# A change to a kernel

A Trainium2 kernel in raw Bass. Each change is traced through the code before it is run; then its result is given, and at the end why.

## The inputs

From the reference program:

~~~python
D_MODEL = 1024
BATCH = 1
SEQ = 512
DEPTH = 2
N_MEM = 256
EPS = 1e-6
SC_WIDTH = D_MODEL // 2
SC_GROUPS = 8
CONV_K = 3
POOL_WIDTH = D_MODEL // 2
POOL_WINDOWS = (2, 4, 8, 16)
POOL_GROUP = POOL_WIDTH // len(POOL_WINDOWS)
EVEN_IN = 3 * SC_WIDTH + POOL_WIDTH
EVEN_MIX = SC_WIDTH + POOL_WIDTH
ML_HEADS = 4
ML_HEAD_DIM = 128
ML_WIDTH = ML_HEADS * ML_HEAD_DIM
ML_CHUNK = 64
MLA_HEADS = 8
QK_NOPE = 64
QK_ROPE = 32
V_DIM = 64
Q_LORA = 384
KV_LORA = 256
MLA_WIDTH = MLA_HEADS * V_DIM
Q_BLOCK = 128
ROPE_THETA = 10000.0
ODD_SIZES = (ML_WIDTH, ML_WIDTH, ML_WIDTH, ML_WIDTH, 2 * ML_HEADS, Q_LORA, KV_LORA, QK_ROPE)
ODD_SPLIT = tuple(int(v) for v in np.cumsum(ODD_SIZES)[:-1])
ODD_IN = sum(ODD_SIZES)
ODD_MIX = ML_WIDTH + MLA_WIDTH
XA_HEADS = 4
XA_HEAD_DIM = 128
XA_WIDTH = XA_HEADS * XA_HEAD_DIM
FFN_HIDDEN = ((8 * D_MODEL + 3 * 256 - 1) // (3 * 256)) * 256
N_EVEN = (DEPTH + 1) // 2
N_ODD = DEPTH // 2
D_MIX = D_MODEL
N_DIRS = 2
DN_HEADS = 4
DN_DK = 128
def setup_inputs(seed=0):
    out = dict(first_inputs(seed))
    for name, value in second_inputs(seed + 1).items():
        if name != "x":
            out[name + "_2"] = value
    return out
def setup_inputs(seed=0):
    import zlib
    import numpy as np
    out = dict(_drawn_inputs(seed))
    spreads = {}
    factors = {'norm_xattn_g': 4.639,
     'mem_norm_g': 3.179,
     'od_q_norm_g': 8.0,
     'od_kv_norm_g': 6.548,
     'ffn1_norm_2': 3.444,
     'dn_norm_2': 19.439,
     'hy_f_freq_2': 8.0,
     'hy_norm_2': 13.217,
     'ffn2_norm_2': 5.882,
     'final_norm_2': 8.42}
    for name, (base, spread) in spreads.items():
        noise = np.random.default_rng([zlib.crc32(name.encode()), seed]).standard_normal(out[name].shape)
        drawn = base * np.exp(spread * noise) if base else spread * noise
        out[name] = __import__('jax').numpy.asarray(drawn.astype(out[name].dtype))
    for name, factor in factors.items():
        out[name] = (out[name] * factor).astype(out[name].dtype)
    return out
~~~

## The kernel

This version passes the check below. Parts that the changes do not touch are left out, as marked.

~~~python
from contextlib import ExitStack
import numpy as np
import concourse.bass as bass
from concourse import mybir
ALU = mybir.AluOpType
ACT = mybir.ActivationFunctionType
AX = mybir.AxisListType
F32 = mybir.dt.float32
F32R = mybir.dt.float32r
P = 128
S = 512
TC = S // P
D = 1024
KD = D // P
# ... lines 15 to 21 left out
NEG = -1e30
# ... lines 23 to 37 left out
        self.nb, self.kc, self.upb, self.bpu = nb, kc, upb, bpu
        self.layer, self.step = layer, step
# ... lines 40 to 45 left out
def linear(name, nblocks, kc, upb=1, bpu=1, out="fm", **kw):
# ... lines 47 to 96 left out
    for st in stages:
        st.plain = plain
        st.late = st.kind == "norm" and st.src == "X"
        st.own, st.early = st.n, 0
        if st.kind in ("norm", "rms"):
# ... lines 102 to 106 left out
        st.opens = st.kind == "linear" and prev is not None and prev.late
# ... lines 108 to 111 left out
        elif st.kind not in ("silu_qk", "rope", "net", "prep"):
            scaled = False
        prev = st
        st.next_unit = u
        st.u0, st.b0, st.h0, st.nrm, st.ffn, st.sq0 = u, b, h, norms, ffns, squares
        st.nth = seen.get(st.kind, 0)
# ... lines 118 to 137 left out
    for n, st in enumerate(hyenas):
        st.nrm_hy = n
    for st in stages:
        st.n_blocks = b
        st.last = st.kind == "linear" and st.u0 + st.nu == u
    return stages, u
def unit_fm(w, cols, ks):
    part = w[:, cols].reshape(-1, P, len(cols))[ks]
    part = part.transpose(1, 0, 2).reshape(P, -1)
    return np.pad(part, ((0, 0), (0, TILES * P - part.shape[1])))
def units_plain(w, kc=None):
    kc = w.shape[0] // P
# ... lines 150 to 163 left out
    for st in stages:
# ... lines 165 to 230 left out
    at, out = 0, {}
# ... lines 232 to 250 left out
    out, at = {}, 0
# ... lines 252 to 281 left out
    at, where = 0, {}
# ... lines 283 to 311 left out
def const_columns():
    ident = np.eye(P, dtype=np.float32)
# ... lines 314 to 317 left out
    mask = np.where(idx[None, :] > idx[:, None], NEG, 0.0)
# ... lines 319 to 327 left out
    parts = {"ident": ident, "invcnt": invcnt.reshape(P, -1), "mask": mask, "tri": tri, "rot": rot, "freq": freq[idx % half][:, None]}
    at, where = 0, {}
# ... lines 330 to 333 left out
def build(nc, wall, xT, memT, params, consts, pos, poolw, params2, consts2, feats, decays, mats, filters, out):
# ... lines 335 to 340 left out
    with ctx:
# ... lines 342 to 358 left out
        def sem(name):
            return ctx.enter_context(nc.semaphore(name))
        X = place("X", [P, KD, S])
# ... lines 362 to 372 left out
        CON = place("CON", [P, n_const])
# ... lines 374 to 388 left out
        EV_YA = put("EV_YA", [P, 4, S])
# ... lines 390 to 404 left out
        OZ = put("OZ", [P, 18, S])
        MV = put("MV", [P, TC, S])
        QM = put("QM", [96, 8, S])
        KM = put("KM", [96, 8, S])
        VM = put("VM", [P, TC, S])
        MPT = OZ[:, 12:17, :].rearrange("p a b -> p (a b)")
        QR = put("QR", [P, 2, S])
        MP = place("MP", [P, TC, S], at=put.at[0] - 4 * 2 * S)
        MS = place("MS", [P, 3, TC], at=put.at[0] + 4 * 2 * S)
# ... lines 414 to 429 left out
        DEST = {"XQ": XQ, "OZ": OZ, "MV": MV, "QM": QM, "KM": KM, "VM": VM, "QR": QR}
        ident = CON[:, ccol["ident"][0]:ccol["ident"][0] + P]
        mask = CON[:, ccol["mask"][0]:ccol["mask"][0] + P]
# ... lines 433 to 435 left out
        ident4 = ident.unsqueeze(1).to_broadcast([P, TC, P])
# ... lines 437 to 439 left out
        ACC = ctx.enter_context(nc.psum_tensor("ACC", [P, 4, S], F32))
        MIX = ctx.enter_context(nc.psum_tensor("MIX", [P, 4, S], F32))
# ... lines 442 to 450 left out
        t_ready = sem("t_ready")
        h_hi = sem("h_hi")
        h_ready = sem("h_ready")
# ... lines 454 to 481 left out
        out_done = sem("out_done")
        pos_landed = sem("pos_landed")
        angle_ready = sem("angle_ready")
        rope_tables = sem("rope_tables")
        rotated = sem("rotated")
        rope_done = sem("rope_done")
# ... lines 488 to 493 stand in the diff
        ma_copied = sem("ma_copied")
        ma_out = sem("ma_out")
        ml_turned = sem("ml_turned")
        ml_abs = sem("ml_abs")
        ml_log = sem("ml_log")
        ml_ls = sem("ml_ls")
# ... lines 500 to 598 left out
                self.eng, self.sem, self.n = eng, s, 0
            def __call__(self, ins):
                self.n = self.n + 1
                ins.then_inc(self.sem, 1)
                self.eng.wait_ge(self.sem, self.n)
        def in_period(st, i):
            per = 2 * st.bpu
# ... lines 606 to 611 stand in the diff
        pcol2, n_par2 = param2_columns()
        ccol2, cvals2 = const2_columns()
        PAR2 = place("PAR2", [P, n_par2], at=mem_at)
        CON2 = place("CON2", [P, cvals2.shape[1]], at=mem_at + (4 * n_par2 + 31) // 32 * 32)
        assert 4 * (n_par2 + cvals2.shape[1]) + 32 < 4 * KD * M_MEM
        negs = CON2[:, ccol2["negs"][0]:ccol2["negs"][0] + 2 * P].rearrange("p (d n) -> p d n", d=2)
# ... lines 618 to 671 left out
        for n, (at, w) in pcol2.items():
            pcol[n] = (at, w)
        COFF = [0, 512, 1024, 896]
        block = ctx.enter_context(nc.Block())
        @block.sync
        def _(sp):
            sp.dma_start(X[:], xT).then_inc(x_landed, 16)
# ... lines 679 to 718 left out
            sp.dma_start(out, X[:]).then_inc(out_done, 16)
# ... lines 720 to 768 left out
        def _(pe):
# ... lines 770 to 773 left out
            def pe_linear(st):
# ... lines 775 to 777 left out
                def period(i):
                    upp = 2 * st.upb
                    bpp = 2 * st.bpu
                    for j in in_period(st, i):
                        b = i * bpp + (st.b0 + j)
                        pair = (st.b0 + j) % 2
# ... lines 784 to 787 left out
                        for q in range(st.upb):
# ... lines 789 to 794 left out
                            if first_block and not tcs:
                                for k in ks:
                                    pe.wait_ge(h_ready, st.hin + k + 1)
                                    for m in range(2):
                                        c0 = (t0 + 2 * k + m) * P
                                        last = three(ACC[:, 2 * pair + m, :], WH[slot][:, c0:c0 + P], WL[slot][:, c0:c0 + P],
                                                     HH[:, k, :], HL[:, k, :], k == 0, k == st.kc - 1)
                            elif tcs:
                                for tc in range(tcs):
                                    if second_block and tc == 2:
                                        late_scale(st.norm)
                                    for k in ks:
                                        if tc == 0 and not st.whole:
                                            pe.wait_ge(h_ready, st.hin + k + 1)
                                        o = ACC[:, 2 * pair:2 * pair + 2, :].rearrange("p a (b n) -> p (a b) n", b=2)[:, tc]
# ... lines 810 to 813 left out
                            else:
                                for m in range(1 if st.half and isinstance(i, int) and i * bpp + j == st.nb - 1 else 2):
                                    if second_block and m == 1:
                                        late_scale(st.norm)
                                    for k in ks:
# ... lines 819 to 823 left out
                                        last = three(ACC[:, 2 * pair + m, 0:width],
# ... lines 825 to 873 left out
            def pe_xattn(st):
                o = st.nth * XH
                def scores(h):
                    if h == 0:
                        pe.wait_ge(block_done, st.b0)
                    if h >= 2:
                        pe.wait_ge(xs_exp, o + h - 1)
                    for tc in range(TC):
                        dst = ACC[:, 2 * (h % 2):2 * (h % 2) + 2, :].rearrange("p a (b n) -> p (a b) n", b=2)[:, tc]
                        mm = pe.matmul(dst, XQ[:, h, tc * P:tc * P + P], XK[:, h, :], start=True, stop=True)
                    mm.then_inc(xs_scores, 1)
                def turn(h):
                    pe.wait_ge(xs_probs, o + h + 1)
                    if h >= 1:
                        pe.wait_ge(xs_copied, o + h)
                    for mc in range(MC):
                        for tc in range(TC):
                            mm = pe.transpose(MIX[:, mc, tc * P:tc * P + P],
                                              XP[:, h % 2, tc, mc * P:mc * P + P], ident)
                    mm.then_inc(xs_turned, 1)
                def output(h):
                    pe.wait_ge(xs_copied, o + h + 1)
                    if h >= 2:
                        pe.wait_ge(t_ready, st.h0 + h - 1)
                    for mc in range(MC):
                        mm = pe.matmul(MIX[:, 2 + h % 2, :], XV[:, mc, h * P:h * P + P], XPT[:, h % 2, mc, :],
                                       start=(mc == 0), stop=(mc == MC - 1))
                    mm.then_inc(xs_out, 1)
# ... lines 902 to 908 left out
                output(XH - 1)
            def pe_prep(st):
                L = st.layer
                if st.step == 2:
# ... lines 913 to 919 left out
                    for tc in range(TC):
                        mm = pe.transpose(MIX[:, 3, 16 * tc:16 * tc + 16], DZ[0:16, 4, tc * P:tc * P + P], ident[0:16, 0:16])
# ... lines 922 to 936 left out
            def pe_delta(st):
# ... lines 938 to 941 left out
                def sums_of_g(h):
                    to = ACC[:, 0:2] if h % 2 == 0 else MIX[:, 2:4]
# ... lines 944 to 946 left out
                    for d in range(2):
                        for c in range(TC):
                            mm = pe.matmul(to[:, d, c * P:c * P + P], g8[:, c, 4 * d + h:4 * d + h + 1].to_broadcast([P, P]),
                                           tri if d == 0 else triT, start=True, stop=True)
                    mm.then_inc(dn_gb, 1)
                def products(h):
                    if h:
                        pe.wait_ge(dn_at, 4 * L + h)
                    for c in range(TC):
                        cs = slice(c * P, c * P + P)
                        mm = pe.matmul(ACC[:, 2 + c // 2, 256 * (c % 2):256 * (c % 2) + 256], DQ[:, 4 + h, cs],
                                       DQ[:, h:h + 5:4, cs], start=True, stop=True)
                    mm.then_inc(dn_kq, 1)
                def turn(h):
                    if h == 0:
                        pe.wait_ge(silu_done, 2 * L + 2)
                    else:
                        pe.wait_ge(dn_kv, 4 * L + h)
                    for c in range(TC):
                        pe.transpose(MIX[:, 0, c * P:c * P + P], DQ[:, 4 + h, c * P:c * P + P], ident)
                        mm = pe.transpose(MIX[:, 1, c * P:c * P + P], DQ[:, 8 + h, c * P:c * P + P], ident)
                    mm.then_inc(dn_tok, 1)
                def left(p, a, lev):
# ... lines 970 to 977 left out
                    for d in range(2):
                        for c in range(TC):
                            mm = pe.matmul(ACC[:, 2 * a + d, c * P:c * P + P], DT[:, h, d, c, :], XI[:, d, TC * h + c, :], start=True, stop=True)
                    mm.then_inc(dn_y, 1)
                def right(p, a, lev):
                    h = 2 * p + a
                    pe.wait_ge(dn_yc, 8 * L + 4 * p + 2 * lev + a + 1)
                    if lev == 0:
                        for d in range(2):
                            for c in range(TC):
                                mm = pe.matmul(ACC[:, 2 * a + d, c * P:c * P + P], XIT[:, d, TC * h + c, :], YS[:, a, d, c, :], start=True, stop=True)
                        mm.then_inc(dn_t, 1)
                def right_turned(p, a, lev):
# ... lines 991 to 993 left out
                    for d in range(2):
                        for c in range(TC):
                            mm = pe.matmul(ACC[:, 2 * a + d, c * P:c * P + P], YS[:, a, d, c, :], XIT[:, d, TC * h + c, :], start=True, stop=True)
                    mm.then_inc(dn_t, 1)
                def keys_solved(p, a):
# ... lines 999 to 1001 left out
                    for d in range(2):
                        for c in range(TC):
                            mm = pe.matmul(ACC[:, 2 * a + d, c * P:c * P + P], KG[:, a, d, c, :], XIT[:, d, TC * h + c, :], start=True, stop=True)
# ... lines 1005 to 1034 left out
                def output(p, s):
                    at = (s, TC - 1 - s)
                    if p and s == 0:
                        pe.wait_ge(dn_oc, 4 * L + 2)
                    if s:
                        for d in range(2):
                            for a in range(2):
                                h, b, cs = 2 * p + a, 2 * d + a, slice(at[d] * P, at[d] * P + P)
                                qe = E1[:, h, cs] if d == 0 else DQ[:, h, cs]
                                pe.matmul(MIX[:, 2 + a, cs], ST[:, (s - 1) % 2, b, :], qe, start=False, stop=False, skip_group_check=True)
                    pe.wait_ge(dn_ub, 8 * L + 4 * p + s + 1)
                    for d in range(2):
                        for a in range(2):
                            h, b, cs = 2 * p + a, 2 * d + a, slice(at[d] * P, at[d] * P + P)
                            mm = pe.matmul(MIX[:, 2 + a, cs], UB[:, b, :], AT[:, h, d, at[d], :], start=(s == 0 and d == 0),
                                           stop=(s == TC - 1), skip_group_check=True)
                    if s == TC - 1:
                        mm.then_inc(dn_o, 1)
                sums_of_g(0)
                sums_of_g(1)
                turn(0)
                products(0)
                sums_of_g(2)
                turn(1)
                products(1)
                sums_of_g(3)
                turn(2)
                products(2)
                turn(3)
# ... lines 1064 to 1082 left out
                output(0, 0)
# ... lines 1084 to 1087 left out
                output(0, 1)
# ... lines 1089 to 1093 left out
                output(0, 2)
# ... lines 1095 to 1098 left out
                output(0, 3)
# ... lines 1100 to 1103 left out
                for s in range(TC):
# ... lines 1105 to 1107 left out
                    output(1, s)
# ... lines 1109 to 1132 left out
            def pe_hyena(st):
# ... lines 1134 to 1136 left out
                def spectrum(n, a, b):
                    for fc, bank in ((0, ACC), (1, MIX)):
# ... lines 1139 to 1144 left out
                for o in range(2):
                    n = 2 * L + o
                    pe.wait_ge(hy_wo, 16 * (n + 1))
                    for q in range(4):
# ... lines 1149 to 1153 left out
                        for back in range(2):
                            first = 1 - back + p + 2 * P * kc
                            mm = pe.matmul(ACC[:, 2 * (q % 2) + back, :], HD[:, first:first + 2 * P - 1:2],
# ... lines 1157 to 1164 left out
                    for q in range(4):
                        p, kc = q // 2, q % 2
                        for m in range(4):
                            first = p + 2 * P * kc
                            mm = pe.transpose(ACC[:, q, m * P:m * P + P], HY[:, m, first:first + 2 * P - 1:2], ident)
# ... lines 1170 to 1181 left out
                            if fc:
                                mm.then_inc(hy_y, 1)
            def pe_mla(st):
                pe.wait_ge(block_done, st.b0)
                for m in range(2):
                    pe.matmul(MIX[:, m, :], rot, QR[:, m, :], start=True, stop=True).then_inc(rotated, 1)
# ... lines 1188 to 1213 stand in the diff
                    for kc in range(TC):
                        mm = pe.matmul(MIX[rows, 3, kc * P:S], VM[:, kc, 64 * h:64 * h + 64],
                                       MPT[:, 1280 * (h % 2) + COFF[kc]:1280 * (h % 2) + COFF[kc] + S - kc * P],
# ... lines 1217 to 1227 stand in the diff
                mm.then_inc(ml_turned, 1)
                pe.wait_ge(ml_ls, 1)
                for j in range(TC):
                    for i in range(j + 1):
                        mm = pe.matmul(MIX[:, 1, 4 * j:4 * j + 4], tri if i == j else ONES[:], LL[:, i, :],
                                       start=(i == 0), stop=(i == j))
                mm.then_inc(ml_f, 1)
                pe.wait_ge(ml_af, 1)
                for tc in range(TC):
                    pe.transpose(MIX[0:4, 2, tc * P:tc * P + P], LA[:, tc, :], ident)
                    mm = pe.transpose(MIX[0:4, 3, tc * P:tc * P + P], LF[:, tc, :], ident)
                mm.then_inc(ml_rows, 1)
                pe.wait_ge(ml_rowsm, 1)
                for tc in range(TC):
                    mm = pe.transpose(MIX[:, 0, 4 * tc:4 * tc + 4], LR[:, 3, tc * P:tc * P + P], ident[0:4, 0:4])
                mm.then_inc(ml_mcol, 1)
                pe.wait_ge(ml_em, 1)
                def head(h):
                    if h:
                        pe.wait_ge(ml_decay, h)
                    pe.matmul(MIX[:, 0, :], ident[0:4, h:h + 1].to_broadcast([4, P]), LR[:, 2, :], start=True, stop=True)
                    pe.matmul(MIX[:, 1, :], ident[0:4, h:h + 1].to_broadcast([4, P]), LR[:, 2, :], start=True, stop=False)
                    pe.matmul(MIX[:, 1, :], mask, ident4, start=False, stop=True).then_inc(ml_bcast, 1)
                    if h:
                        pe.wait_ge(ml_sw, h)
                    for kc in range(TC):
                        a, n = COFF[kc], S - kc * P
                        mm = pe.matmul(ACC[:, a // S, a % S:a % S + n], OZ[:, 4 + h, kc * P:kc * P + P],
                                       OZ[:, h, kc * P:S], start=True, stop=True)
                    mm.then_inc(ml_scores, 1)
                def sums(h):
                    pe.wait_ge(ml_sw, h + 1)
                    for tc in range(TC):
                        for kc in range(tc + 1):
                            a = COFF[kc] + (tc - kc) * P
# ... lines 1263 to 1266 left out
                    for kc in range(TC):
                        mm = pe.matmul(MIX[:, 3, kc * P:S], MV[:, kc, h * P:h * P + P],
                                       LW[:, h % 2, COFF[kc]:COFF[kc] + S - kc * P], start=(kc == 0), stop=(kc == TC - 1),
# ... lines 1270 to 1297 left out
        def _(act):
            step = Steps(act, act_step)
            def split_hi(n, add, i):
# ... lines 1301 to 1305 left out
                act.activation(WH[n % 2][:], RAW[n % 2][:], ACT.Copy).then_inc(w_hi, 1)
            def act_linear(st):
                def period(i):
                    for j in in_period(st, i):
                        b = i * (2 * st.bpu) + (st.b0 + j)
                        pair = (st.b0 + j) % 2
# ... lines 1312 to 1318 left out
                        if st.feeds and b < st.b0 + st.nb - 1:
                            c = 2 * (b - st.b0)
                            if st.feeds.early:
                                act.wait_ge(unit_done, st.u0)
                                hi_chunks(st.feeds.h0, range(c + 2), first=c)
# ... lines 1324 to 1329 left out
                        if st.out in ("conv5", "conv3"):
                            act.wait_ge(block_done, b + 1)
                            for m in range(2):
                                ch = i * 4 + (2 * (st.first + j) + m)
                                dst = DEST[st.dest][:, bass.ds(ch, 1), :].rearrange("p a n -> p (a n)")
                                if st.out == "conv5":
                                    a = act.activation(dst, CVT[:, j, m, :], ACT.Copy,
                                                       scale=PAR2[:, bass.ds(ch + (pcol[f"conv5{st.layer}"][0] + 24), 1)])
                                else:
                                    a = act.activation(dst, CVT[:, j, m, :], ACT.Identity,
                                                       scale=PAR2[:, bass.ds(ch + (pcol[f"conv3{st.layer}"][0] + 12), 1)],
                                                       bias=PAR2[:, bass.ds(ch + pcol[f"conv3b{st.layer}"][0], 1)])
                            a.then_inc(cv_center, 1)
                        if st.out == "even" and j == 0:
# ... lines 1344 to 1346 left out
                            act.activation(EV_GC[:], ACC[:, 2 * pair, :], ACT.Copy).then_inc(ev_gc, 1)
                periods(act, st, period)
            def hi_chunks(h0, dests, width=S, first=0):
                for c, d in list(enumerate(dests))[first:]:
                    act.wait_ge(t_ready, h0 + c + 1)
                    act.activation(HH[:, d, 0:width], T[:, (h0 + c) % 2, 0:width], ACT.Copy).then_inc(h_hi, 1)
            def square(st, c):
                if st.sq0 + c >= 2:
                    act.wait_ge(sq_used, st.sq0 + c - 1)
                src = {"X": X, "Z": OZ, "HY": HY}[st.src]
# ... lines 1357 to 1370 left out
            def act_root(st):
                act.wait_ge(sq_used, st.sq0 + st.n)
                act.activation(RN[:, 0, :], MIX[:, 0, 0:TC], ACT.Sqrt, bias=EPSC[:], scale=1.0 / (P * st.n)).then_inc(root_ready, 1)
            def act_norm(st):
                if not st.late:
                    act_squares(st)
                    act_root(st)
                    hi_chunks(st.h0, range(st.d0, st.d0 + st.n))
# ... lines 1379 to 1383 left out
                hi_chunks(st.h0, range(st.n), first=st.early)
# ... lines 1385 to 1391 left out
            def act_even(st):
                hi_chunks(st.h0, range(8))
            def act_xattn(st):
                o = st.nth * XH
                for h in range(XH):
# ... lines 1397 to 1399 left out
                    for tc in range(TC):
                        src = ACC[:, 2 * (h % 2):2 * (h % 2) + 2, :].rearrange("p a (b n) -> p (a b) n", b=2)[:, tc]
                        a = act.activation(XP[:, h % 2, tc, :], src, ACT.Exp, bias=XS[:, h % 2, 0, tc:tc + 1],
# ... lines 1403 to 1406 left out
                    if h >= 2:
                        hi_chunks(st.h0 + h - 2, [h - 2])
                copy_turned(st, XH - 1)
                hi_chunks(st.h0 + XH - 2, [XH - 2, XH - 1])
            def copy_turned(st, h):
# ... lines 1412 to 1415 left out
                act.activation(XPT[:, h % 2, :, :], MIX[:, 0:2, :], ACT.Copy).then_inc(xs_copied, 1)
            def act_mem(st):
                if st.nth == 0:
                    act_mem_norm(st)
                hi_chunks(st.h0, range(KD), M_MEM)
            def act_mem_norm(st):
# ... lines 1422 to 1428 left out
                act.activation(RN[:, 0, 0:MC], MIX[:, 0, 0:MC], ACT.Sqrt, bias=EPSC[:], scale=1.0 / D).then_inc(mem_root, 1)
# ... lines 1430 to 1434 left out
            def act_prep(st):
# ... lines 1436 to 1444 left out
                if st.step == 3:
# ... lines 1446 to 1449 left out
                    act.activation(GL[:, 2], GL[:, 1], ACT.Exp, scale=-1.0)
                    act.activation(GL[:, 4, 0, :], PAR2[:, pcol[f"alog{L}"][0]:pcol[f"alog{L}"][0] + 8], ACT.Exp).then_inc(dn_ge, 1)
                    act.wait_ge(dn_ge, 4 * L + 2)
                    act.activation(GL[:, 6], GL[:, 0], ACT.Ln)
                    act.activation(GL[:, 5], GL[:, 2], ACT.Ln, bias=ONES[:, 0:1]).then_inc(dn_ge, 1)
# ... lines 1455 to 1458 left out
                if st.step == 5:
                    act.wait_ge(dn_gc, 2 * L + 2)
                    for k in range(3):
                        a = act.activation(GT[:, 3 + k], GT[:, k], ACT.Exp)
                    a.then_inc(dn_ge, 1)
            def act_delta(st):
# ... lines 1465 to 1467 left out
                def decays(h):
                    o = 4 * L + h
                    sums = ACC[:, 0:2] if h % 2 == 0 else MIX[:, 2:4]
                    act.wait_ge(dn_dg, o + 1)
                    act.activation(DT[:, h], DT[:, h], ACT.Exp).then_inc(dn_dt, 1)
                    if h >= 2:
                        act.wait_ge(dn_qe, o - 1)
                    act.activation(E1[:, h, :], sums[:, 0, :], ACT.Exp)
                    act.activation(T[:, h % 2, :], sums[:, 1, :], ACT.Exp).then_inc(dn_e1, 1)
                def copy_tokens(h):
# ... lines 1478 to 1480 left out
                    act.activation(DQ[:, 4 + h:9 + h:4, :], MIX[:, 0:2, :], ACT.Copy).then_inc(dn_kv, 1)
                def grown_keys(p, a):
# ... lines 1483 to 1487 left out
                    for d in range(2):
                        for c in range(TC):
                            k = act.activation(KG[:, a, d, c, :], DQ[:, 4 + h, c * P:c * P + P], ACT.Copy, scale=EG[:, d, c, h:h + 1])
                    k.then_inc(dn_kgd, 1)
                def copy_left(p, a, lev):
                    act.wait_ge(dn_y, 8 * L + 4 * p + 2 * lev + a + 1)
                    act.activation(YS[:, a].rearrange("p d c n -> p d (c n)"), ACC[:, 2 * a:2 * a + 2, :], ACT.Copy).then_inc(dn_yc, 1)
                def copy_keys(p, a):
                    act.wait_ge(dn_uw, 4 * L + 2 * p + a + 1)
                    act.activation(WT[:, 2 * p + a].rearrange("p d c n -> p d (c n)"), ACC[:, 2 * a:2 * a + 2, :], ACT.Copy,
                                   scale=-1.0).then_inc(dn_wt, 1)
                def copy_values(p, s):
# ... lines 1500 to 1502 left out
                    act.activation(SQ[:, 0, :], MIX[:, 0, :], ACT.Copy).then_inc(dn_ub, 1)
                def copy_out(p):
                    act.wait_ge(dn_o, 2 * L + p + 1)
                    for a in range(2):
                        act.activation(DQ[:, 8 + 2 * p + a, :], MIX[:, 2 + a, :], ACT.Copy).then_inc(dn_oc, 1)
# ... lines 1508 to 1543 left out
                hi_chunks(st.h0, range(4))
# ... lines 1545 to 1548 left out
            def act_hyena(st):
                L = st.layer
                split_hi(st.next_unit, 0, 0)
                for o in range(2):
                    n = 2 * L + o
                    for k in range(2):
                        for fc, bank in ((0, ACC), (1, MIX)):
# ... lines 1556 to 1558 left out
                            act.activation(T[:], bank[:, 1:4:2, :], ACT.Copy).then_inc(hy_odd, 1)
                        if k == 0:
                            act.wait_ge(hy_zt, n + 1)
                            act.activation(ZT, ACC[:], ACT.Copy).then_inc(hy_ztc, 1)
            def act_rope(st):
                act.wait_ge(angle_ready, 1)
                act.activation(SIN[:], ANG[:, 2, :], ACT.Sin)
                act.activation(COS[:], ANG[:, 3, :], ACT.Sin).then_inc(rope_tables, 1)
            def act_mla(st):
# ... lines 1568 to 1593 stand in the diff
                act.wait_ge(act_step, 1)
                act.activation(LT[:, 2, :], LT[:, 1, :], ACT.Ln, bias=ONES[:, 0:1]).then_inc(ml_log, 1)
                act.activation(OZ[:, 8:12, :], OZ[:, 8:12, :], ACT.Sigmoid).then_inc(ml_sig, 1)
                act.wait_ge(ml_mcol, 1)
                act.activation(LN[:, 0, :], MIX[:, 0, 0:16], ACT.Exp).then_inc(ml_em, 1)
                for h in range(4):
                    act.wait_ge(ml_bcast, h + 1)
                    if h:
                        act.wait_ge(ml_sw, h)
                    for kc in range(TC):
                        a, n = COFF[kc], S - kc * P
                        d = act.activation(LE[:, a:a + P], MIX[:, 1, kc * P:kc * P + P], ACT.Exp, bias=LA[:, kc, h:h + 1])
                        if n > P:
                            act.activation(LE[:, a + P:a + n], MIX[:, 0, (kc + 1) * P:S], ACT.Exp, bias=LA[:, kc, h:h + 1])
# ... lines 1608 to 1613 left out
                hi_chunks(st.h0, range(4))
# ... lines 1615 to 1626 left out
        def _(v):
# ... lines 1628 to 1631 left out
            def dve_linear(st):
# ... lines 1633 to 1638 left out
                def period(i):
                    if not (st.opens and isinstance(i, int) and i == 0):
                        step.n = i * per + n0
                    for j in in_period(st, i):
                        b = i * (2 * st.bpu) + (st.b0 + j)
                        pair = (st.b0 + j) % 2
# ... lines 1645 to 1655 left out
                        two = ACC[:, 2 * pair:2 * pair + 2, :]
                        off = i * (2 * st.bpu) + j
                        if st.out in ("conv5", "conv3"):
# ... lines 1659 to 1661 left out
                            v.tensor_tensor(CVT[:, j], two, scale2, ALU.mult).then_inc(block_done, 1)
                            v.wait_ge(cv_center, cv)
                            for k in taps:
                                for m in range(2):
                                    ch = i * 4 + (2 * (st.first + j) + m)
                                    sh = k - mid
                                    to = slice(max(0, -sh), S - max(0, sh))
                                    fr = slice(max(0, sh), S - max(0, -sh))
                                    w = PAR2[:, bass.ds(ch + (pcol[f"{st.out}{st.layer}"][0] + 12 * k), 1)]
                                    dst = DEST[st.dest][:, bass.ds(ch, 1), to].rearrange("p a n -> p (a n)")
# ... lines 1672 to 1677 left out
                        elif st.out == "fm" and st.half and isinstance(off, int) and off == st.nb - 1:
                            v.tensor_tensor(DEST[st.dest][:, 2 * off, :], two[:, 0, :], scale, ALU.mult).then_inc(block_done, 1)
                        elif st.out == "fm" and st.scaled:
                            v.tensor_tensor(DEST[st.dest][:, bass.ds(off * 2, 2), :], two, scale2, ALU.mult).then_inc(block_done, 1)
                        elif st.out == "fm":
                            v.tensor_copy(DEST[st.dest][:, bass.ds(off * 2, 2), :], two).then_inc(block_done, 1)
                        elif st.out == "fm_mem":
                            v.tensor_copy(XK[:, bass.ds(off * 2, 2), :], two[:, :, 0:M_MEM]).then_inc(block_done, 1)
                        elif st.out == "tm_mem":
                            v.tensor_copy(XV[:, :, bass.ds(off * 256, 256)],
                                          ACC[:, 2 * pair, :].rearrange("p (b n) -> p b n", b=2)).then_inc(block_done, 1)
                        elif st.out == "tm" and st.scaled:
                            v.tensor_tensor(DEST[st.dest][:, :, bass.ds(off * 256, 256)],
                                            two.rearrange("p a (b n) -> p (a b) n", b=2),
                                            RN[:, 4, :].unsqueeze(2).to_broadcast([P, TC, 256]), ALU.mult).then_inc(block_done, 1)
                        elif st.out == "tm":
                            v.tensor_copy(DEST[st.dest][:, :, bass.ds(off * 256, 256)],
                                          two.rearrange("p a (b n) -> p (a b) n", b=2)).then_inc(block_done, 1)
                        elif st.out == "nope":
                            dst = DEST[st.dest][0:64, 4 * off:4 * off + 4, :].rearrange("p (m e) n -> p m e n", e=2)
                            v.tensor_copy(dst[:, :, 0, :], two[0:64])
                            v.tensor_copy(dst[:, :, 1, :], two[64:128]).then_inc(block_done, 1)
                        elif st.out == "resid":
                            x2 = X[:, bass.ds(off * 2, 2), :]
                            v.scalar_tensor_tensor(x2, two, st.scale, x2, ALU.mult, ALU.add).then_inc(block_done, 1)
# ... lines 1703 to 1706 left out
                        elif st.out == "ffn":
                            f = i * 2 + (st.ffn * KF + j)
                            v.tensor_tensor(SG[:], two[:, 0, :], scale, ALU.mult).then_inc(gate_ready, 1)
                            if not (isinstance(i, int) and f < 2):
                                v.wait_ge(hid_ready, f - 1)
                            v.tensor_tensor(T[:, j, :], two[:, 1, :], scale, ALU.mult).then_inc(block_done, 1)
# ... lines 1713 to 1719 left out
                        elif st.out == "even" and j == 0:
                            v.wait_ge(ev_gc, i + 1)
                            v.tensor_tensor(EV_U[:], two[:, 1, :], scale, ALU.mult).then_inc(block_done, 1)
# ... lines 1723 to 1729 left out
                        elif st.out == "even":
                            ya, one = EV_YA[:, bass.ds(i, 1), :], scale.unsqueeze(1)
                            step(v.tensor_tensor(ya, two[:, 0:1, :], one, ALU.mult))
                            step(v.tensor_tensor(ya, ya, EV_CV[:].unsqueeze(1), ALU.mult))
                            v.tensor_tensor(EV_XB[:, bass.ds(i, 1), :], two[:, 1:2, :], one, ALU.mult).then_inc(block_done, 1)
# ... lines 1735 to 1764 left out
            def late_chunks(st, first, end):
                for c in range(first, end + 1):
                    if c < end:
                        if st.h0 + c >= 2:
                            v.wait_ge(h_ready, st.h0 + c - 1)
                        v.tensor_scalar(T[:, (st.h0 + c) % 2, :], X[:, c, :], par(st.gain, c), None, ALU.mult).then_inc(t_ready, 1)
# ... lines 1771 to 1773 left out
            def dve_norm(st):
# ... lines 1775 to 1786 left out
                src = {"X": X, "Z": OZ, "HY": HY}[st.src]
# ... lines 1788 to 1791 left out
            def dve_rms(st):
# ... lines 1793 to 1795 left out
                for c in range(KD):
                    step(v.scalar_tensor_tensor(X[:, c, :], X[:, c, :], par(st.gain, c), MIX[:, 1, :], ALU.mult, ALU.mult))
# ... lines 1798 to 1833 left out
            def dve_xattn(st):
                o = st.nth * XH
                def maximum(h):
                    v.wait_ge(xs_scores, o + h + 1)
                    src = ACC[:, 2 * (h % 2):2 * (h % 2) + 2, :].rearrange("p a (b n) -> p (a b) n", b=2)
                    step(v.tensor_reduce(XS[:, h % 2, 2, :], src, AX.X, ALU.max))
# ... lines 1840 to 1878 left out
            def dve_mla(st):
# ... lines 1880 to 1883 left out
                v.tensor_tensor(SQ[0:32, 0, :], T[0:32, 0, :], T[0:32, 1, :], ALU.add).then_inc(rope_done, 1)
                v.wait_ge(rope_done, 1)
                for m in range(2):
                    step(v.tensor_tensor(T[:, 0, :], QR[:, m, :], COS[:], ALU.mult))
                    step(v.tensor_tensor(T[:, 1, :], MIX[:, m, :], SIN[:], ALU.mult))
                    for j in range(4):
                        r = slice(32 * j, 32 * j + 32)
                        a = v.tensor_tensor(QM[64:96, 4 * m + j, :], T[r, 0, :], T[r, 1, :], ALU.add)
# ... lines 1892 to 1900 stand in the diff
                    step(v.reciprocal(MS[:, 2, :], MS[:, 1, :]))
                    for tc in range(TC):
                        a = v.tensor_scalar(MP[:, tc, 0:P * (tc + 1)], MP[:, tc, 0:P * (tc + 1)], MS[:, 2, tc:tc + 1], None, ALU.mult)
                    a.then_inc(ma_probs, 1)
                    v.wait_ge(ma_probs, h + 1)
                def pair(c):
# ... lines 1907 to 1922 stand in the diff
                v.wait_ge(ml_turned, 1)
                step(v.tensor_tensor(LG[:], MIX[:, 0, 0:32].rearrange("p (a b) -> p a b", a=TC),
                                     bias.unsqueeze(1).to_broadcast([P, TC, 8]), ALU.add))
                f, i = LG[:, :, 4:8], LG[:, :, 0:4]
                v4 = lambda ap: ap.rearrange("p (a b) -> p a b", a=TC)
                v.scalar_tensor_tensor(v4(LT[:, 0, :]), f, -1.0, f, ALU.mult, ALU.max).then_inc(ml_abs, 1)
# ... lines 1929 to 1942 left out
                for h in range(4):
# ... lines 1944 to 1947 left out
                    v.scalar_tensor_tensor(LW[:, h % 2, :], ACC[:].rearrange("p a b -> p (a b)")[:, 0:1280], float(P) ** -0.5,
# ... lines 1949 to 2020 left out
            def dve_delta(st):
# ... lines 2022 to 2027 left out
                kq = ACC[:, 2:4, :].rearrange("p a (b s n) -> p (a b) s n", b=2, s=2)
                def differences(h):
                    sums = ACC[:, 0:2, :] if h % 2 == 0 else MIX[:, 2:4, :]
# ... lines 2031 to 2061 left out
                def corner(tile, a, h, d, rows, cols):
                    return v.tensor_scalar(tile[rows, d, TC * h:TC * h + TC, cols],
                                           ACC[rows, 2 * a + d, :].rearrange("p (c n) -> p c n", c=TC)[:, :, cols], -1.0, None, ALU.mult)
# ... lines 2065 to 2171 left out
            def dve_hyena(st):
                L = st.layer
                def combine(n, fc, dst):
                    bank = (ACC, MIX)[fc]
# ... lines 2176 to 2192 left out
                for o in range(2):
                    n = 2 * L + o
                    for q in range(4):
# ... lines 2196 to 2198 left out
                        step(v.tensor_tensor(a, ACC[:, 2 * (q % 2), :], DEC[:, q % 2, 0, :], ALU.mult))
                        step(v.tensor_tensor(b, ACC[:, 2 * (q % 2) + 1, :], DEC[:, q % 2, 1, :], ALU.mult))
# ... lines 2201 to 2265 left out
~~~

## The check

Each version is built for the chip and then run in the instruction-level simulator with its race detector on. The run must end, and the outputs must be finite and agree with the reference within bounds. A version can fail by a data race, a semaphore race, a deadlock, NaN or inf, wrong values, a read of memory that it has not written, or a refusal by the build. The simulator fills memory that was never written with NaN and refuses most reads of bytes that still belong to an earlier tile. The race detector takes semaphore waits and drains, with what follows from them, as order. Queue order serves between TensorE's matmuls and transposes, except in the row-tile case below; on another engine it does not order a compute instruction's write after an earlier compute instruction's read, whatever the distance. It also counts as data races, when nothing orders them, two engines on one PSUM bank and 32-partition quadrant, reads included; two matmuls from different row tiles of one tiling mode into one bank and quadrant; and two Pool instructions in which different Q7 cores both read or both write the same 16 partitions, the cores being counted from each operand's start partition. A wait on an engine's compute instruction covers its earlier compute instructions. Most reads of SBUF or PSUM bytes last written under another tensor's name are refused, padding included.

## Change 1, to the kernel above

~~~diff
--- before.py
+++ after.py
@@ -488,6 +488,7 @@
         kr_spread = sem("kr_spread")
         ma_scores = sem("ma_scores")
         ma_max = sem("ma_max")
+        ma_freed = sem("ma_freed")
         ma_exp = sem("ma_exp")
         ma_probs = sem("ma_probs")
         ma_turned = sem("ma_turned")
@@ -606,6 +607,11 @@
             return range(min(per, st.nb - i * per) if isinstance(i, int) else per)
         def unit_of(st, i, j):
             return st.u0 + j, i * (2 * st.upb)
+        def causal_scores(h):
+            one, two = 2 * (h % 2), 2 * (h % 2) + 1
+            return [ACC[:, two, 384:512], MIX[:, 2, 0:256], ACC[:, two, 0:384], ACC[:, one, :]]
+        def causal_turned(kc):
+            return [MIX[:, 0, :], MIX[:, 1, 0:384], MIX[:, 0, 0:256], MIX[:, 1, 384:512]][kc]
         def done_after(st, i, j):
             n, add = unit_of(st, i, (j // st.bpu + 1) * st.upb)
             return n + add
@@ -1188,26 +1194,34 @@
                 pe.matmul(MIX[0:32, 2, :], rot[0:32, 0:32], OZ[0:32, 17, :], start=True, stop=True).then_inc(rotated, 1)
                 def scores(h):
                     if h == 0:
+                        pe.wait_ge(rope_done, 2)
+                        pe.wait_ge(kr_spread, 1)
+                    if h == 4:
                         pe.wait_ge(rope_done, 3)
-                        pe.wait_ge(kr_spread, 1)
-                    else:
-                        pe.wait_ge(ma_exp, h)
-                    for tc in range(TC):
+                    if h >= 2:
+                        pe.wait_ge(ma_exp, h - 1)
+                    for tc in (3, 2, 0, 1):
                         n = P * (tc + 1)
-                        pe.matmul(ACC[:, tc, 0:n], QM[:, h, tc * P:tc * P + P], KM[:, h, 0:n], start=True, stop=False)
-                        mm = pe.matmul(ACC[:, tc, n - P:n], ident, mask, start=False, stop=True)
-                    mm.then_inc(ma_scores, 1)
+                        if tc == 1 and h:
+                            pe.wait_ge(ma_freed, h)
+                        to = causal_scores(h)[tc]
+                        pe.matmul(to, QM[:, h, tc * P:tc * P + P], KM[:, h, 0:n], start=True, stop=False)
+                        mm = pe.matmul(to[:, n - P:n], ident, mask, start=False, stop=True)
+                        if tc < 2:
+                            mm.then_inc(ma_scores, 1)
                 def turn(h):
                     pe.wait_ge(ma_probs, h + 1)
                     if h:
-                        pe.wait_ge(ma_copied, h)
-                    for kc in range(TC):
-                        for tc in range(kc, TC):
-                            at = COFF[kc] + (tc - kc) * P
-                            mm = pe.transpose(MIX[:, at // S, at % S:at % S + P], MP[:, tc, kc * P:kc * P + P], ident)
-                    mm.then_inc(ma_turned, 1)
+                        pe.wait_ge(ma_copied, 3 * h)
+                    for kcs in ((0,), (1, 3), (2,)):
+                        if kcs == (2,):
+                            pe.wait_ge(ma_copied, 3 * h + 1)
+                        for kc in kcs:
+                            for tc in range(kc, TC):
+                                mm = pe.transpose(causal_turned(kc)[:, (tc - kc) * P:(tc - kc) * P + P], MP[:, tc, kc * P:kc * P + P], ident)
+                        mm.then_inc(ma_turned, 1)
                 def output(h):
-                    pe.wait_ge(ma_copied, h + 1)
+                    pe.wait_ge(ma_copied, 3 * h + 3)
                     if h >= 2 and h % 2 == 0:
                         pe.wait_ge(t_ready, st.h0 + h // 2)
                     rows = slice(64 * (h % 2), 64 * (h % 2) + 64)
@@ -1217,11 +1231,14 @@
                                        start=(kc == 0), stop=(kc == TC - 1), skip_group_check=True)
                     mm.then_inc(ma_out, 1)
                 scores(0)
-                for h in range(8):
+                scores(1)
+                turn(0)
+                for h in range(1, 8):
                     if h < 7:
                         scores(h + 1)
                     turn(h)
-                    output(h)
+                    output(h - 1)
+                output(7)
             def pe_mlstm(st):
                 for tc in range(TC):
                     mm = pe.transpose(MIX[:, 0, 8 * tc:8 * tc + 8], OZ[32:40, 17, tc * P:tc * P + P], ident[32:40, 32:40])
@@ -1568,26 +1585,33 @@
                 act.wait_ge(rope_done, 1)
                 act.activation(KM[64:96, :, :], SQ[0:32, 0, :].unsqueeze(1).to_broadcast([32, 8, S]), ACT.Copy).then_inc(kr_spread, 1)
                 for h in range(8):
-                    act.wait_ge(ma_max, h + 1)
                     if h:
-                        act.wait_ge(ma_turned, h)
-                        copy_causal(st, h - 1)
+                        copy_causal(h - 1, 0)
+                        copy_causal(h - 1, 1)
+                        act.wait_ge(ma_turned, 3 * h)
                     else:
                         act.wait_ge(rope_done, 3)
-                    for tc in range(TC):
-                        a = act.activation(MP[:, tc, 0:P * (tc + 1)], ACC[:, tc, 0:P * (tc + 1)], ACT.Exp, bias=MS[:, 0, tc:tc + 1],
+                    act.wait_ge(ma_max, h + 1)
+                    for tc in (1, 3, 2, 0):
+                        a = act.activation(MP[:, tc, 0:P * (tc + 1)], causal_scores(h)[tc], ACT.Exp, bias=MS[:, 0, tc:tc + 1],
                                            scale=96.0 ** -0.5, accum_out=MS[:, 1, tc:tc + 1])
+                        if tc == 1:
+                            a.then_inc(ma_freed, 1)
                     a.then_inc(ma_exp, 1)
-                    if h >= 2 and h % 2 == 0:
+                    if h:
+                        copy_causal(h - 1, 2)
+                    if h >= 3 and h % 2:
                         hi_chunks(st.h0 + h // 2 - 1, [4 + h // 2 - 1])
-                act.wait_ge(ma_turned, 8)
-                copy_causal(st, 7)
-                hi_chunks(st.h0 + 3, [7])
-            def copy_causal(st, h):
-                if h >= 2:
+                for part in range(3):
+                    copy_causal(7, part)
+                hi_chunks(st.h0 + 2, [6, 7])
+            def copy_causal(h, part):
+                act.wait_ge(ma_turned, 3 * h + part + 1)
+                if h >= 2 and part == 0:
                     act.wait_ge(ma_out, h - 1)
-                act.activation(MPT[:, 1280 * (h % 2):1280 * (h % 2) + 1280],
-                               MIX[:, 0:3, :].rearrange("p a b -> p (a b)")[:, 0:1280], ACT.Copy).then_inc(ma_copied, 1)
+                at = 1280 * (h % 2) + (0, 512, 1024)[part]
+                act.activation(MPT[:, at:at + (512, 512, 256)[part]], MIX[:, (0, 1, 0)[part], 0:(512, 512, 256)[part]], ACT.Copy)\
+                    .then_inc(ma_copied, 1)
             def act_mlstm(st):
                 act.wait_ge(ml_abs, 1)
                 act.activation(LT[:, 1, :], LT[:, 0, :], ACT.Exp, scale=-1.0).then_inc(act_step, 1)
@@ -1892,9 +1916,11 @@
                     a.then_inc(rope_done, 1)
                     v.wait_ge(rope_done, m + 2)
                 def maximum(h):
-                    v.wait_ge(ma_scores, h + 1)
-                    for tc in range(TC):
-                        step(v.tensor_reduce(MS[:, 2, tc:tc + 1], ACC[:, tc, 0:P * (tc + 1)], AX.X, ALU.max))
+                    v.wait_ge(ma_scores, 2 * h + 1)
+                    for tc in (3, 2, 0, 1):
+                        if tc == 1:
+                            v.wait_ge(ma_scores, 2 * h + 2)
+                        step(v.tensor_reduce(MS[:, 2, tc:tc + 1], causal_scores(h)[tc], AX.X, ALU.max))
                     v.tensor_scalar(MS[:, 0, :], MS[:, 2, :], -96.0 ** -0.5, None, ALU.mult).then_inc(ma_max, 1)
                 def probs(h):
                     v.wait_ge(ma_exp, h + 1)
@@ -1907,16 +1933,21 @@
                     v.wait_ge(ma_out, 2 * c + 2)
                     v.wait_ge(h_ready, st.h0 + c - 1)
                     v.tensor_copy(T[:, (st.h0 + c) % 2, :], MIX[:, 3, :]).then_inc(t_ready, 1)
+                def pair_lo(c):
                     v.wait_ge(h_hi, st.h0 + c + 1)
                     v.tensor_tensor(HL[:, 4 + c, :], T[:, (st.h0 + c) % 2, :], HH[:, 4 + c, :], ALU.subtract).then_inc(h_ready, 1)
                 maximum(0)
                 for h in range(8):
                     probs(h)
+                    if h >= 5 and h % 2:
+                        pair_lo((h - 5) // 2)
+                    if h >= 3 and h % 2:
+                        pair((h - 3) // 2)
                     if h < 7:
                         maximum(h + 1)
-                    if h >= 2 and h % 2 == 0:
-                        pair(h // 2 - 1)
                 pair(3)
+                pair_lo(2)
+                pair_lo(3)
             def dve_mlstm(st):
                 bias = PAR[:, pcol["gbias"][0]:pcol["gbias"][0] + 8]
                 LGf = LG[:].rearrange("p a b -> p (a b)")
~~~

### Trace

1. The diff, in order.
 - `ma_freed`: new semaphore.
 - `causal_scores(h)`: score destinations in ACC banks 0/1 or 2/3, plus MIX bank 2. `causal_turned(kc)`: MIX banks 0 and 1.
 - PE `scores`: rope waits split, tc order (3, 2, 0, 1), two `ma_scores` increments per head.
 - PE `turn`: three `ma_turned` increments per head. `output`: waits `ma_copied` 3h+3.
 - PE main loop: scores run one head ahead, outputs one head behind.
 - ACT: copies in three parts, exp in order (1, 3, 2, 0), `hi_chunks` on odd h and a new tail.
 - DVE: `maximum` in the new order; `pair` split into `pair` and `pair_lo`, both moved.

2. Shapes. tc=3 takes `ACC[:, one, :]`, 512 columns; tc=2 takes 384; tc=0 takes 128 at 384:512 of the same bank; tc=1 takes 256 of MIX bank 2. Each width equals 128(tc+1). Does the `start=True` of tc=0 harm tc=2 in its bank? The Trainium skill's PSUM page says that such a start clears the bank's bits but not its data. The tc=2 group has already added its mask on 256:384, so nothing accumulates there afterwards. No damage.

3. Turned layout. Part 0 copies MIX bank 0 to MPT offset 0. Part 1 copies bank 1 to 512:1024, with kc=1 at 512 and kc=3 at 896. Part 2 copies 256 columns to 1024. This agrees with `COFF = [0, 512, 1024, 896]`.

4. Rope waits. Heads 0 to 3 of QM are written with m=0, which leaves `rope_done` at 2; heads 4 to 7 bring 3. `scores(0)` waits 2 and `kr_spread` 1, and `scores(4)` waits 3. Does `scores(0)` write a bank that DVE is still reading for m=1? DVE reads MIX bank 1, while PE writes ACC 0, 1 and MIX 2. Bank 2's rotation product feeds the sum that gives `rope_done` 1. MP overlaps QR, since its start is `put.at[0] - 4 * 2 * S`, but ACT still waits `rope_done` 3 before its first exp. Clear.

5. Score reuse. `scores(2)` writes ACC 0/1 after `ma_exp` 1, which is head 0's exp finished. `scores(7)` waits `ma_exp` 6, head 5. For MIX bank 2, `scores(h)` waits `ma_freed` h, the tc=1 exp of head h-1; DVE's maximum of that head precedes `ma_max`, which that exp awaited. Neither engine is left on the bank.

6. DVE maximum. `ma_scores` reaches 2h+1 after tc=0 and 2h+2 after tc=1, and the waits match. `MS[:, 0]` for h+1 is rewritten after `probs(h)` has waited `ma_exp` h+1, so ACT has finished with the old bias.

7. Turn and copies. At head 0, `ma_turned` goes 1, 2; the third part waits `ma_copied` 1, which ACT gives at the top of h=1 after `ma_turned` 1. ACT then waits `ma_turned` 3 before overwriting MP. `turn(1)` waits `ma_copied` 3, given after exp(1). `output(0)` waits 3 as well. For h=2, part 0 waits `ma_out` 1, met by `output(0)` in PE's trip 1. At h=7, part 0 waits `ma_out` 6, from `output(5)` in trip 6. No cycle there.

8. DVE pairs against PE. `pair(0)` at h=3 waits `ma_out` 2, from `output(1)` in PE trip 2. `output(2)` in trip 3 waits `t_ready` h0+1, given by `pair(0)` after `probs(3)`. `pair(1)` is at h=5, `pair(2)` at h=7 with `ma_out` 6, and `pair(3)` at the end with `ma_out` 8. T slot reuse: `pair(2)` waits `h_ready` h0+1 after `pair_lo(0)` at h=5; `pair(3)` waits h0+2 after `pair_lo(1)` at h=7. These close.

9. ACT's high chunks. The line is `if h >= 3 and h % 2: hi_chunks(st.h0 + h // 2 - 1, [4 + h // 2 - 1])`.
 - h=3: index 0, dest 4, `h_hi` h0+1.
 - h=5: index 1, dest 5, h0+2.
 - h=7: index 2, dest 6, waits `t_ready` h0+3, gives h0+3.
 The tail is `hi_chunks(st.h0 + 2, [6, 7])`. Its c=0 waits `t_ready` h0+3 (already met) and writes `HH[:, 6, :]` a second time, giving `h_hi` h0+4. Its c=1 waits h0+4 and writes `HH[:, 7, :]`, giving h0+5. The removed code made four increments (h=2, 4, 6 and one tail); this makes five.

10. Does some wait still order DVE behind these writes? After `pair(3)`, `pair_lo(2)` waits `h_hi` h0+3 and reads `HH[:, 6, :]`. That value comes from the copy at h=7, so the second write of the same bytes is not covered by it. `ma_out` 8 from `output(7)` waits `ma_copied` 24, which ACT posts before the repeated chunk copy, so this path does not cover it either. ACT's wait for the repeat is `t_ready` h0+3, already given before `pair_lo(2)`. Read and write are unordered.

11. `pair_lo(3)` waits `h_hi` h0+4. The repeat of chunk 2 supplies that value, while the write of `HH[:, 7, :]` supplies only h0+5. DVE therefore reads `HH[:, 7, :]` with no wait covering ACT's write. ACT's write is ordered after `pair(3)` through `t_ready` h0+4, but nothing orders it before the subtraction. If the read came first, HL chunk 7 would be formed from an old HH. Could this hang instead? The extra increment only makes `h_hi` waits easier to meet, so every `wait_ge` on it still passes.

12. Weighing. The ACC/MIX reshuffle, the copies and the slot reuse all hold in the printed lines. The duplicated chunk leaves two HH accesses unordered between ACT and DVE on every schedule, at the end of this stage. Wrong low parts are a possible consequence, but the missing order is certain and would be reported first. The forecast is a data race on HH in the tail of the MLA stage.

Verdict before the run: it fails with a data race (chance of passing: 3 in 100).

### Result

The version failed with a data race.

~~~text
RaceCondition: Single-core race (core 0)
READ(HH_50) without proper synchronization with prior op WRITE(HH_50) which is Activation instruction #291, but this READ is only synchronized with Activation instructions through #290.
Prior Instruction I-14016 : ACT Activation wait:S[t_ready]>=60 out=[dt.float32r@HH_50_set+3072:[[4096, 128], [1, 512]]] in=[dt.float32@T_63_set+512:[[1024, 128], [1, 512]], 0, 1, 0] func=ActivationFunctionType.Copy  update:S[h_hi]++1
Current Instruction I-16642 : DVE TensorTensor wait:S[h_hi]>=60 out=[dt.float32r@HL_51_set+3072:[[4096, 128], [1, 512]]] in=[dt.float32@T_63_set+512:[[1024, 128], [1, 512]], dt.float32r@HH_50_set+3072:[[4096, 128], [1, 512]]] op=AluOpType.subtract  update:S[h_ready]++1
~~~

## Trying a fix

Step 10 found it. Offset 3072 is `HH[:, 6, :]`; 60 is h0+3 in both waits. Activation #291 is the tail repeat, and #290 is the copy covered through `ma_copied` 24 and `ma_out` 8. The tail has to write chunk 7 alone.

~~~diff
--- before.py
+++ after.py
@@ -1605,5 +1605,5 @@
                 for part in range(3):
                     copy_causal(7, part)
-                hi_chunks(st.h0 + 2, [6, 7])
+                hi_chunks(st.h0 + 3, [7])
             def copy_causal(h, part):
                 act.wait_ge(ma_turned, 3 * h + part + 1)
~~~

The loop writes chunks 4, 5 and 6 at h=3, 5 and 7; the tail now waits `t_ready` h0+4 and writes chunk 7 as the fourth `h_hi` increment. `pair_lo(3)` then waits for exactly that write, and later stages see the old count. `pair(3)` needs only `ma_out` 8 and `h_ready` h0+2, so no cycle appears. A second fault hidden in the moved score and copy banks is the remaining risk; the recounted waits hold. Chance of passing: 91 in 100.

The patched version passed the check.

The run confirms the tail's count and shows no second fault under this check; the patched version was not run on a chip. The patch cures the fault and gives up none of the new banks or order. "The tail has to write chunk 7 alone" is too strong: stopping the loop's `hi_chunks` before h=7 and keeping `[6, 7]` in the tail also writes each chunk once, with chunk 6 copied after head 7's parts.

## Why change 1 failed

A wait for at least a count covers ACT's instructions only up to the one that meets it, and the message says that no other wait carries this read past Activation #290. Before the change, the loop copied three chunks and the tail the fourth, so each count stood for one chunk.

The reported pair alone rewrites the same values. The surplus increment, however, lets `pair_lo(3)` pass before `HH[:, 7, :]` is written. By the code's counts a chip could form wrong low parts (not run).

The trace in hindsight. The forecast was right. Step 10 decided it: it named the second write of `HH[:, 6, :]`, saw that the `ma_out` 8 path ends before it, and placed the unordered read in `pair_lo(2)`. Step 9's counts hold: four increments before, five after.

Step 4's claim that the bank 2 rotation feeds `rope_done` 1 rests partly on left-out lines. The patched version settles the doubts of steps 2 to 8 under this check, since it keeps the new banks, copies and pair order. Step 11's second fault, the early read of `HH[:, 7, :]`, was not reported; the patched version does not have it.

To carry over. When a software-pipelined loop is shifted and its tail rewritten, list every chunk index that the loop and the tail issue: a chunk issued twice makes a counted semaphore run one ahead for the chunks after it, and leaves its second write uncovered unless another wait covers it.
